# Hymba layer: HGRN scan heads, attention heads and an MLP

A Trainium2 kernel in Tile, and a series of changes to it. Each change is traced through the code, then its result is given.

`HT.load` brings in a transposed token tile and multiplies it by the norm gain `c.g1`. `HT.put` multiplies it by the per-token RMS factor `c.r1` and splits it into the F32R buffers `hi` and `lo`. `mm3` sums three products per contraction slice in PSUM, and `hgrn_proj` runs six token groups through it to make `g.v`, `g.f`, `g.q` and `g.gate`. `hgrn_tile` turns these into scan outputs and states; attention, the output projection and the MLP use the same split products. `weave` interleaves the generators, and the framework's dependency tracking sets the semaphores that order engines and DMAs on shared buffers.

## The inputs

The reference program's inputs, by name, type and shape:

~~~text
x_prompt: float32 [1, 2048, 1024]
x_sample: float32 [8, 16, 1024]
state_hgrn: float32 [1, 8, 4, 128, 128]
cache_k: float32 [1, 8, 256, 8, 64]
cache_v: float32 [1, 8, 256, 8, 64]
lb_param: float32 [1, 512]
norm1_g: float32 [1, 1024]
w_in: float32 [1, 1024, 3584]
hg_norm_g: float32 [1, 512]
rel_bias: float32 [1, 8, 257]
att_norm_g: float32 [1, 512]
w_out: float32 [1, 1024, 1024]
norm2_g: float32 [1, 1024]
w_up: float32 [1, 1024, 4096]
w_down: float32 [1, 4096, 1024]
final_norm_g: float32 [1024]
~~~

## The kernel

This version passes the check below. Parts that the changes do not touch are left out, as marked.

~~~python
from contextlib import ExitStack
import concourse.bass as bass
import concourse.tile as tile
from concourse import mybir
from concourse.masks import make_identity
from concourse._compat import with_exitstack
F32 = mybir.dt.float32
F32R = mybir.dt.float32r
BF16 = mybir.dt.bfloat16
U8 = mybir.dt.uint8
AF = mybir.ActivationFunctionType
ALU = mybir.AluOpType
PSUM = bass.MemoryType.PSUM
DRAM = bass.MemoryType.DRAM
P = 128
D = 1024
KT = D // P
NPT = 16
NTT = 17
HGH = 4
AH = 8
DFF = 4096
EPS = 1e-6
BIG = 1e30
WC = 256
GROUPS = [[0, 1, 16], [2, 3, 4], [5, 6, 7], [8, 9, 10], [11, 12, 13], [14, 15]]
GROUPS_M = [list(range(0, 6)), list(range(6, 12)), list(range(12, 17))]
TODO = [("p", 0), ("p", 1)]
for _g in range(2, len(GROUPS)):
    TODO += [("p", _g), ("o", range(3 * _g - 6, 3 * _g - 3))]
TODO.append(("o", range(12, 14)))
NV = 10
HN = KT * P * max(len(x) for x in GROUPS_M)
def splits(n):
    k = -(-n // 512)
    s = n // k
    return [(i * s, s) for i in range(k)]
LAG1, LAG = 18.0, 36.0
class Ctx:
    pass
def consts(c, pool):
    nc = c.nc
    c.ident = pool.tile([P, P], F32, name="ident")
    make_identity(nc, c.ident)
    c.ones = pool.tile([P, P], F32, name="ones")
    nc.gpsimd.memset(c.ones, 1.0)
    c.r1 = pool.tile([P, NTT], F32, name="r1")
    c.r1_known = set()
    c.mhalf = pool.tile([P, 8], F32, name="mhalf")
    nc.gpsimd.memset(c.mhalf, -0.5)
def gain_tile(c, pool, name, a):
    n = a.shape[-1]
    t = pool.tile([P, n], F32, name=name)
    c.nc.sync.dma_start(out=t, in_=a.broadcast_to([P, n]))
    return t
def gain_rows(c, t, a, ps_pool, tag):
    nc = c.nc
    n = a.shape[-1]
    nc.sync.dma_start(out=t[0:1, :], in_=a)
    def spread():
        for o in range(0, n, 512):
            ps = ps_pool.tile([P, 512], F32, tag=tag, name="grow_ps")
            nc.tensor.matmul(ps, c.ones[0:1, :], t[0:1, o:o + 512], start=True, stop=True)
            nc.scalar.copy(t[:, o:o + 512], ps)
    return spread
def rsq(c, ss, n, width, key="", r=None):
    nc = c.nc
    if r is None:
        r = c.small.tile([P, 8], F32, tag="r" + key, name="r", bufs=4)
    nc.gpsimd.tensor_scalar(out=r[:, :n], in0=ss, scalar1=1.0 / width, scalar2=EPS,
                            op0=ALU.mult, op1=ALU.add)
    nc.gpsimd.tensor_tensor(out=r[:, :n], in0=r[:, :n], in1=c.mhalf[:, :n], op=ALU.pow)
    return r
def sumsq(c, x, n, key=""):
    nc = c.nc
    junk = c.junk.tile([P, n], BF16, tag="junk" + key.replace("y", ""), name="junk")
    ss = c.small.tile([P, 1], F32, tag="ss" + key, name="ss", bufs=4)
    nc.scalar.activation(junk[:, :n], x, AF.Square, accum_out=ss)
    return ss
def rows(c, prompt, sample, t):
    return prompt[t * P:(t + 1) * P, :] if t < NPT else sample
def transpose_split(c, src, hi, lo, col, nk=KT):
    nc = c.nc
    for k0 in range(0, nk, 4):
        ps = c.ps_tx.tile([P, 4, P], F32, tag=c.ps_tx_tag, name="tx")
        for k in range(4):
            nc.tensor.transpose(ps[:, k, :], src[:, (k0 + k) * P:(k0 + k + 1) * P], c.ident)
        h = hi[:, k0:k0 + 4, col:col + P]
        nc.scalar.copy(h, ps)
        nc.vector.tensor_tensor(out=lo[:, k0:k0 + 4, col:col + P], in0=ps, in1=h.bitcast(F32),
                                op=ALU.subtract)
def norm_rows(c, x, g, out, key=""):
    r = rsq(c, sumsq(c, x, D, key), 1, D, key)
    c.nc.vector.scalar_tensor_tensor(out=out, in0=x, scalar=r[:, 0:1], in1=g,
                                     op0=ALU.mult, op1=ALU.mult)
def weave(a, na, b, nb):
    done = [0.0, 0.0]
    live = [True, True]
    turn = None
    idle = 0
    while any(live):
        i = turn if turn is not None else int(done[0] * nb > done[1] * na)
        turn = None
        if not live[i]:
            i = 1 - i
        try:
            w = next((a, b)[i])
        except StopIteration:
            live[i] = False
            continue
        if w is None:
            turn = 1 - i
            idle += 1
            if idle > 1 or not live[1 - i]:
                yield None
                idle = 0
        else:
            done[i] += w
            idle = 0
            yield w
def run(gen):
    for w in gen:
        assert w is not None
class HT:
    def __init__(self, c, tiles):
        self.c, self.tiles, self.next, self.ld = c, tiles, 0, []
        self.hi, self.lo = c.hT
    def ready(self):
        return True
    def pre(self, n=1):
        while n and len(self.ld) < len(self.tiles) and self.ready():
            self.ld.append(self.load(self.tiles[len(self.ld)]))
            n -= 1
    def add(self):
        j = self.next
        if j == len(self.tiles) or not self.ready():
            return
        self.next += 1
        self.pre(j + 1 - len(self.ld))
        self.put(self.ld[j], slice(j * P, (j + 1) * P))
        self.pre()
    def load(self, t):
        c, nc = self.c, self.c.nc
        first = t not in c.r1_known
        if first:
            token_scale(c, t, c.xfirst[t])
        xT = c.xin.tile([P, D], F32, tag="x", name="xT")
        nc.sync.dma_start(out=xT, in_=c.xT[t])
        xT = xT.rearrange("p (k t) -> p k t", k=KT)
        eng = nc.vector if first and t != NPT else nc.gpsimd
        eng.tensor_tensor(out=xT, in0=xT, in1=c.g1[:, :, None].broadcast_to([P, KT, P]), op=ALU.mult)
        rb = c.small.tile([P, P], F32, tag="rb", name="rb", bufs=3)
        nc.scalar.activation(rb, c.ones, AF.Copy, scale=c.r1[:, t:t + 1])
        return xT, rb
    def put(self, x, col):
        c, nc = self.c, self.c.nc
        xT, rb = x
        ps = c.ps_tx.tile([P, 4, P], F32, tag=c.ps_tx_tag, name="rT")[:, 0, :]
        nc.tensor.matmul(ps, rb, c.ident, start=True, stop=True)
        nc.vector.tensor_tensor(out=xT, in0=xT, in1=ps[:, None, :].broadcast_to([P, KT, P]), op=ALU.mult)
        h = self.hi[:, :, col]
        nc.scalar.copy(h, xT)
        nc.vector.tensor_tensor(out=self.lo[:, :, col], in0=xT, in1=h.bitcast(F32), op=ALU.subtract)
def token_scale(c, t, x):
    c.r1_known.add(t)
    rsq(c, sumsq(c, x, D), 1, D, r=c.r1[:, t:t + 1])
def token_scales(c, tiles):
    x = None
    for t in list(tiles) + [None]:
        if x is not None:
            token_scale(c, last, x)
        if t is not None:
            last, x = t, c.xst.tile([P, D], F32, tag="x", name="x")
            c.nc.scalar.dma_start(out=x, in_=rows(c, c.x_prompt, c.x_sample, t))
        yield
class OT(HT):
    def __init__(self, c, tiles, ready=lambda: True):
        super().__init__(c, tiles)
        self.ready = ready
    def load(self, t):
        c = self.c
        og = c.xin.tile([P, D], F32, tag="x", name="og")
        c.nc.sync.dma_start(out=og, in_=c.og[t * P:(t + 1) * P, :])
        return og
    def put(self, og, col):
        transpose_split(self.c, og, self.hi, self.lo, col.start)
def wpools(c, s, bufs, raws, xs):
    c.xin = s.enter_context(c.tc.tile_pool(reuse_waits="tile", name="xin", bufs=xs))
    c.junk = s.enter_context(c.tc.tile_pool(reuse_waits="tile", name="junk", bufs=1))
    c.wraw = s.enter_context(c.tc.tile_pool(reuse_waits="tile", name="wraw", bufs=raws))
    c.wsp = s.enter_context(c.tc.tile_pool(reuse_waits="tile", name="wsp", bufs=bufs))
RAW, PIECE = 1024, 512
class W:
    def __init__(self, c, w, ncol=WC, pool=None):
# ... lines 195 to 197 left out
        for r0 in range(0, w.shape[1], RAW):
            raw = c.wraw.tile([P, RAW], F32, tag="wraw", name="wraw")
            nc.sync.dma_start(out=raw, in_=w[:, r0:r0 + RAW])
            for o in range(0, RAW, PIECE):
                rw = raw[:, o:o + PIECE]
                hi = (pool or c.wsp).tile([P, PIECE], F32R, tag="whi", name="whi")
                lo = (pool or c.wsp).tile([P, PIECE], F32R, tag="wlo", name="wlo")
                nc.scalar.copy(hi, rw)
                nc.vector.tensor_tensor(out=lo, in0=rw, in1=hi.bitcast(F32), op=ALU.subtract)
                self.p.append(tuple(x.rearrange("p (k c) -> p k c", k=kp) for x in (hi, lo)))
    def hi(self, k, s):
        return self.p[k // self.kp][0][:, k % self.kp, s]
    def lo(self, k, s):
        return self.p[k // self.kp][1][:, k % self.kp, s]
def wseq(c):
    srcs = [(c.w_in[i], WC) for _ in GROUPS for i in (4, 2, 3, 0, 1, 5, 6, 7)]
    for kind, _ in TODO:
        srcs += [(c.w_in[i], WC) for i in (12, 8, 9, 10, 11, 13)] if kind == "p" else \
            [(c.w_out[i], WC) for i in range(D // WC)]
    for _ in GROUPS_M:
# ... lines 218 to 226 left out
def mm3(c, ps, pairs, parts=1):
    nc = c.nc
    n = len(pairs)
    for i, (lh, ll, rh, rl) in enumerate(pairs):
        nc.tensor.matmul(ps, lh, rh, start=(i == 0), stop=False)
        nc.tensor.matmul(ps, lh, rl, start=False, stop=False)
        nc.tensor.matmul(ps, ll, rh, start=False, stop=(i == n - 1))
        if (i + 1) % (n // parts) == 0 and i + 1 < n:
            yield
PARTS = 2
Y1, Y2 = 1.7, 1.7
def proj_fm(c, w, hT, n, parts=PARTS):
    hi, lo = hT.hi, hT.lo
    for f in range(WC // P):
        fs = slice(f * P, (f + 1) * P)
        for c0, cn in splits(n):
            ps = c.ps_mm.tile([P, 512], F32, tag="mm", name="mm")[:, :cn]
            cs = slice(c0, c0 + cn)
            for _ in mm3(c, ps, [(w.hi(k, fs), w.lo(k, fs), hi[:, k, cs], lo[:, k, cs]) for k in range(KT)], parts):
                yield f, cs, None
            yield f, cs, ps
def proj_tm(c, w, hT, js, parts=PARTS):
    hi, lo = hT.hi, hT.lo
    full = slice(0, WC)
    for j in js:
        ts = slice(j * P, (j + 1) * P)
        ps = c.ps_mm.tile([P, 512], F32, tag="mm", name="mm")[:, :WC]
        for _ in mm3(c, ps, [(hi[:, k, ts], lo[:, k, ts], w.hi(k, full), w.lo(k, full)) for k in range(KT)], parts):
            yield j, None
        yield j, ps
def fm_cost(cs):
    return 0.01 * (cs.stop - cs.start) / PARTS
TM_COST = 2.6 / PARTS
def lower_bound(c, pool):
    nc = c.nc
    a = pool.tile([P, 4], F32, name="lb_a")
    e = pool.tile([P, 4], F32, name="lb_e")
    c.lb = pool.tile([P, 4], F32, name="lb")
    c.lb1 = pool.tile([P, 4], F32, name="lb1")
    row = c.small.tile([P, P], F32, tag="rb", name="rb", bufs=3)[0:4, :]
    nc.sync.dma_start(out=row, in_=c.lb_param.rearrange("o (h p) -> (o h) p", p=P))
    ps = c.ps_tx.tile([P, 4, P], F32, tag=c.ps_tx_tag, name="lbT")[:, 0, :4]
    nc.tensor.transpose(ps, row, c.ident[0:4, 0:4])
    nc.vector.tensor_copy(a, ps)
    mx = pool.tile([P, 4], F32, name="lb_m")
    nc.vector.tensor_copy(mx, a)
    nc.vector.tensor_tensor(out=a, in0=a, in1=mx, op=ALU.subtract)
    nc.scalar.activation(e, a, AF.Exp)
    nc.vector.reciprocal(a, e)
    nc.vector.tensor_tensor(out=e, in0=e, in1=a, op=ALU.mult)
    nc.vector.tensor_tensor(out=c.lb, in0=e, in1=e, op=ALU.subtract)
    nc.vector.tensor_scalar(out=c.lb1, in0=c.lb, scalar1=-1.0, scalar2=1.0, op0=ALU.mult, op1=ALU.add)
def hgrn_proj(c, gs, start):
    nc = c.nc
    hT = start
    GMAX = max(len(x) for x in GROUPS) * P
    flat = c.qf
    b = c.h0p.tile([P, HN], F32, tag="h_lo", name="bias")
    c.bias = b[:, :AH * 640].rearrange("p (h k) -> p h k", h=AH)
    c.oa = b[:, AH * 640:AH * 640 + D]
    for gi, g in enumerate(gs):
        tiles = GROUPS[gi]
        n = len(tiles) * P
        nxt = None
        g.v = [c.hv.tile([P, 512], F32, tag="v", name="v") for _ in tiles]
        def tok(w, dst, ch, sig, done, pre=None):
            for j in range(len(tiles)):
                if pre:
                    pre()
                for _, ps in proj_tm(c, w, hT, [j]):
                    if ps is None:
                        yield TM_COST
                        continue
                    d = dst[j][:, ch * WC:(ch + 1) * WC]
                    if sig:
                        sg = c.sig.tile([P, 512], F32, tag="sig", name="sig")[:, :WC]
                        nc.scalar.activation(sg, ps, AF.Sigmoid)
                        nc.gpsimd.tensor_tensor(out=sg, in0=sg, in1=c.hgain[:, ch * WC:(ch + 1) * WC], op=ALU.mult)
                        nc.vector.tensor_tensor(out=d, in0=ps, in1=sg, op=ALU.mult)
                    else:
                        nc.scalar.copy(d, ps)
                    yield TM_COST
                done.append(j)
        w = next(c.ws)
        yield from tok(w, g.v, 0, False, [], pre=hT.add)
        scales = token_scales(c, GROUPS[gi + 1] if gi + 1 < len(gs) else [])
        o = 4 * GMAX * (gi % 2)
        g.q, g.f = (flat[:, x:x + HGH * GMAX].rearrange("p (h n) -> p h n", h=HGH)[:, :, :n]
                    for x in (2 * o, 2 * o + HGH * GMAX))
        for ch in range(2):
            w = next(c.ws)
            for f, cs, ps in proj_fm(c, w, hT, n):
                if ps is None:
                    yield fm_cost(cs)
                    continue
                h = ch * 2 + f
                sg = c.sig.tile([P, 512], F32, tag="sig", name="sig")[:, :cs.stop - cs.start]
                nc.scalar.activation(sg, ps, AF.Sigmoid)
                nc.vector.tensor_scalar(out=g.f[:, h, cs], in0=sg, scalar1=c.lb1[:, h:h + 1],
                                        scalar2=c.lb[:, h:h + 1], op0=ALU.mult, op1=ALU.add)
                next(scales, None)
                yield fm_cost(cs)
        if 1 <= gi <= 4:
            att_bias(c, 2 * gi - 2, 2)
        for ch in range(2):
            w = next(c.ws)
            for f, cs, ps in proj_fm(c, w, hT, n):
                if ps is None:
                    yield fm_cost(cs)
                    continue
                nc.scalar.copy(g.q[:, ch * 2 + f, cs], ps)
                next(scales, None)
                yield fm_cost(cs)
        g.fq = True
        if not gi:
            c.hgain_put()
        w = next(c.ws)
        yield from tok(w, g.v, 1, False, [])
        g.gate = [c.hv.tile([P, 512], F32, tag="gate", name="gate") for _ in tiles]
        for ch in range(2):
            w = next(c.ws)
            if ch:
                nxt = HT(c, GROUPS[(gi + 1) % len(gs)])
            fin = []
            for cost in tok(w, g.gate, ch, True, fin):
                if nxt and len(fin) > nxt.next:
                    nxt.add()
                    cost += 0.5
                yield cost
        g.ready = True
        hT = nxt
    yield from att_v(c, c.vt, GROUPS[0], hT)
    c.hT0 = hT
def hgrn_tile(c, g, j, t, seq):
    nc = c.nc
    sample = t == NPT
    ts = slice(j * P, (j + 1) * P)
    q, f = g.q[:, :, ts], g.f[:, :, ts]
    top = 16 if sample else P
    qp = c.hw.tile([P, HGH, P], F32, tag="qp", name="qp")
    ks = c.hw.tile([P, HGH, P], F32, tag="ks", name="ks")
    tp = c.hw.tile([P, HGH * P], F32, tag="tp", name="tp")
    sc = c.hw.tile([P, HGH, P], F32, tag="sc", name="sc")
    nc.vector.tensor_tensor(out=qp, in0=q, in1=f, op=ALU.mult)
    nc.scalar.activation(ks, f, AF.Copy, bias=1.0, scale=-1.0)
    ps = c.ps_sc.tile([P, HGH, P], F32, tag=f"sc{seq % 2}", name="ps_sc")
    for h in range(HGH):
        nc.tensor.matmul(ps[:, h, :], ks[:, h, :], q[:, h, :], start=True, stop=True)
    nc.vector.tensor_tensor(out=sc, in0=ps, in1=c.ident[:, None, :].broadcast_to([P, HGH, P]), op=ALU.mult)
    tcur, B, off, lev = f, 1, 0, 0
    while B < top:
        n2 = P // (2 * B)
        ps = c.ps_sc.tile([P, HGH, P], F32, tag=f"sc{seq % 2}", name="ps_sc")
        if B >= 32:
            for n in range(n2):
                s0, t0 = 2 * B * n, 2 * B * n + B
                for h in range(HGH):
                    nc.tensor.matmul(ps[s0:s0 + B, h, t0:t0 + B], ks[:, h, s0:s0 + B],
                                     qp[:, h, t0:t0 + B], start=True, stop=True)
                nc.scalar.copy(sc[s0:s0 + B, :, t0:t0 + B], ps[s0:s0 + B, :, t0:t0 + B])
        else:
            pc = ps.rearrange("p h t -> p (h t)")[:, :HGH * 64].rearrange("p (m b) -> p m b", b=B)
            up = qp.rearrange("p h (n two b) -> p h n two b", two=2, b=B)[:, :, :, 1, :]
            for h in range(HGH):
                nc.tensor.matmul(pc[:, h * n2:(h + 1) * n2, :], ks[:, h, :], up[:, h], start=True, stop=True)
            nc.vector.copy_predicated(sc.rearrange("p h (n two b) -> p (h n) two b", two=2, b=B)[:, :, 1, :],
                                      c.lmask[:, lev, :].rearrange("p (m b) -> p m b", b=B), pc)
# ... lines 394 to 414 left out
    ps = c.ps_st.tile([P, HGH, P], F32, tag="st", name="ps_kt")
    for h in range(HGH):
        nc.tensor.transpose(ps[:, h, :], ks[:, h, :], c.ident)
    kt = c.hw.tile([P, HGH, P], F32, tag="kt", name="kt", bufs=1)
    nc.scalar.copy(kt, ps)
    po = c.ps_o.tile([P, HGH, P], F32, tag="o", name="ps_o")
    vv = v.rearrange("p (h d) -> p h d", h=HGH)
    if not sample:
# ... lines 423 to 427 left out
        pst = c.ps_st.tile([P, HGH, P], F32, tag="st", name="ps_st")
# ... lines 429 to 439 left out
    else:
        for h in range(HGH):
            nc.tensor.matmul(po[:, h, :], sc[:, h, :], vv[:, h, :], start=True, stop=False)
            for b0 in range(0, 8, 4):
                s0 = c.smp.tile([P, 4, P], F32, tag="s0", name="s0")
                nc.sync.dma_start(out=s0, in_=c.state_in[b0:b0 + 4, h].rearrange("b k v -> k b v"))
                qm = c.qm[b0 // 4]
                nc.vector.tensor_copy(qm.rearrange("p (b x) -> p b x", x=144)[:, :, 16 * b0:16 * b0 + 16],
                                      qp[:, h, 16 * b0:16 * b0 + 64].rearrange("p (b x) -> p b x", b=4))
                vm = c.smp.tile([P, 4, P], F32, tag="vm", name="vm")
                nc.vector.tensor_tensor(out=vm, in0=vv[:, h, None, :].broadcast_to([P, 4, P]),
                                        in1=c.brow[:, b0:b0 + 4, None].broadcast_to([P, 4, P]), op=ALU.mult)
                for b in range(4):
                    nc.tensor.matmul(po[:, h, :], qm[:, b * P:(b + 1) * P], s0[:, b, :],
                                     start=False, stop=(b0 + b == 7))
                pst = c.ps_st.tile([P, HGH, P], F32, tag="st", name="ps_st")
                nc.tensor.matmul(pst, kt[:, h, :], vm, start=True, stop=True)
                for b in range(4):
                    nc.vector.scalar_tensor_tensor(out=s0[:, b, :], in0=s0[:, b, :],
                                                   scalar=tcur[:, h, b0 + b:b0 + b + 1], in1=pst[:, b, :],
                                                   op0=ALU.mult, op1=ALU.add)
                nc.sync.dma_start(out=c.o_ss[b0:b0 + 4, h].rearrange("b k v -> k b v"), in_=s0)
                yield 0.375
    ss = c.small.tile([P, 4], F32, tag="ss4", name="ss4", bufs=4)
    junk = c.junk.tile([P, P], BF16, tag="junkh", name="junk")
# ... lines 465 to 467 left out
    ob = c.ob.tile([P, 512], F32, tag="ob", name="ob")
    for h in range(HGH):
        hs = slice(h * P, (h + 1) * P)
        nc.vector.scalar_tensor_tensor(out=ob[:, hs], in0=po[:, h, :], scalar=r[:, h:h + 1], in1=gate[:, hs],
                                       op0=ALU.mult, op1=ALU.mult)
    nc.gpsimd.dma_start(out=c.og[t * P:(t + 1) * P, 0:512], in_=ob)
    c.seq += 1
    yield 2.0
def phase_hgrn(c):
    tc, nc = c.tc, c.nc
    with ExitStack() as s:
        def pool(name, bufs, **k):
            return s.enter_context(tc.tile_pool(reuse_waits="tile", name=name, bufs=bufs, **k))
# ... lines 481 to 487 left out
        c.ps_mm = pool("h_psmm", 2, space=PSUM)
        c.ps_tx, c.ps_tx_tag = pool("h_pstr", 2, space=PSUM), "tx"
        c.ps_sc = pool("h_pssc", 1, space=PSUM)
        c.ps_o = pool("h_pso", 1, space=PSUM)
        c.ps_st = pool("h_psst", 1, space=PSUM)
        c.state = cp.tile([P, HGH, P], F32, name="state")
        c.qf = c.h0p.tile([P, HN], F32, tag="h_hi", name="qf")
        c.xfirst = {}
        for j, t in enumerate(GROUPS[0]):
            c.xfirst[t] = c.qf[:, j * D:(j + 1) * D]
            nc.scalar.dma_start(out=c.xfirst[t], in_=rows(c, c.x_prompt, c.x_sample, t))
        hT = HT(c, GROUPS[0])
        hT.add()
        next(c.ws)
        hT.add()
        hT.add()
        lower_bound(c, cp)
        c.lmask = cp.tile([P, 5, HGH * 64], U8, name="lmask")
        mf = c.xst.tile([P, D], F32, tag="x", name="mf")[:, :5 * 64]
        nc.sync.dma_start(out=mf, in_=c.m_lev)
        nc.vector.tensor_copy(c.lmask.rearrange("p l (h t) -> p l h t", h=HGH),
                              mf.rearrange("p (l t) -> p l t", l=5)[:, :, None, :].broadcast_to([P, 5, HGH, 64]))
        c.brow = cp.tile([P, 8], F32, name="brow")
        nc.sync.dma_start(out=c.brow, in_=c.m_row)
        c.qm = [cp.tile([P, 4 * 144], F32, name=f"qm{i}") for i in range(2)]
        for x in c.qm:
            nc.gpsimd.memset(x, 0.0)
        c.hgain = cp.tile([P, 512], F32, name="hgain")
        c.hgain_put = gain_rows(c, c.hgain, c.hg_g, c.ps_tx, c.ps_tx_tag)
        gs = [Ctx() for _ in GROUPS]
        for g in gs:
            g.ready = g.fq = False
        def turn(act):
            while True:
                idle = True
                for x in list(act):
                    w = next(x, 0)
                    if w == 0:
                        act.remove(x)
                        return
                    if w is not None:
                        idle = False
                        yield w
                if idle:
                    yield None
        def scan():
            act, seq = [], 0
            c.seq = 0
            yield LAG1
            for g, tiles in zip(gs, GROUPS):
                while not g.fq:
                    yield None
                for j, t in enumerate(tiles):
                    if len(act) == 2:
                        yield from turn(act)
                    act.append(hgrn_tile(c, g, j, t, seq))
# ... lines 544 to 547 left out
def att_bias(c, h0, n):
    nc = c.nc
    b = c.bias[:, h0:h0 + n, :]
    nc.sync.dma_start(out=b, in_=c.bias_p[:, h0:h0 + n, :])
    nc.vector.tensor_scalar(out=b, in0=b, scalar1=-1.0, scalar2=None, op0=ALU.mult)
    nc.vector.memset(b[0:64, :, 576:640], BIG)
    nc.vector.memset(b[64:128, :, 0:64], BIG)
def att_finish(c, o, t):
    nc = c.nc
    r = rsq(c, sumsq(c, o, 512, "a"), 1, 512, "a")
    nc.vector.scalar_tensor_tensor(out=o, in0=o, scalar=r[:, 0:1], in1=c.again, op0=ALU.mult, op1=ALU.mult)
    nc.gpsimd.dma_start(out=c.og[t * P:(t + 1) * P, 512:1024], in_=o)
def att_group(c, g, tiles):
    nc = c.nc
    tiles = [t for t in tiles if t < NPT]
    oT = c.ob.tile([P, 3, 4, P], F32, tag="oT", name="oT", bufs=1)
    rs = [c.small.tile([P, AH], F32, tag=f"rsum{j}", name="rs") for j in range(len(tiles))]
    for ft in range(4):
        while g.nk <= ft or (ft >= 2 and not g.nv):
            yield None
        poT = c.ps_po.tile([P, 4, P], F32, tag="po", name="ps_oT")
        q, ql = g.q[ft]
        for j, i in enumerate(tiles):
# ... lines 571 to 577 left out
            Ss = [c.ps_s.tile([P, 2, 512], F32, tag="S", name="S") for _ in range(2)]
# ... lines 579 to 585 left out
            for e, S in enumerate(Ss):
                h = 2 * ft + e
                s = c.sp.tile([P, 640], F32, tag="s", name="s")
                m = c.small.tile([P, 1], F32, tag="m", name="m", bufs=4)
# ... lines 590 to 601 left out
            for e, (S, s) in enumerate(st):
                pt = c.pt.tile([P, 5, P], F32, tag="pt", name="pt")
# ... lines 604 to 618 left out
    for j, i in enumerate(tiles):
        ps = c.ps_po.tile([P, 4, P], F32, tag="po", name="tr")
        for ft in range(4):
            nc.tensor.transpose(ps[:, ft, :], oT[:, j, ft, :], c.ident)
        rr = c.small.tile([P, AH], F32, tag="rr", name="rr", bufs=3)
# ... lines 624 to 631 left out
def att_sample(c, qbd, kraw, vs):
    nc = c.nc
    bias = c.smp.tile([P, 272], F32, tag="sbias", name="sbias", bufs=1)
    nc.sync.dma_start(out=bias, in_=c.bias_s)
    nc.vector.tensor_scalar(out=bias, in0=bias, scalar1=-1.0, scalar2=None, op0=ALU.mult)
    oT = c.smp.tile([P, 4, P], F32, tag="oT", name="oT")
    pn = c.smp.tile([P, 8, P], F32, tag="pn", name="pn")
    for b in range(8):
        vc = c.smp.tile([P, 2, 512], F32, tag="vc", name="vc", bufs=2)
        kT = c.smp.tile([P, 4, 272], F32, tag="kT", name="kT", bufs=2)
# ... lines 642 to 644 left out
        S = c.ps_smp.tile([P, 512], F32, tag="sp", name="S")
# ... lines 646 to 648 left out
        s = c.smp.tile([P, 272], F32, tag="s", name="s")
        m = c.small.tile([P, 1], F32, tag="m", name="m", bufs=4)
        nc.vector.tensor_tensor_reduce(out=s[:, :272], in0=S[:, :272], in1=bias, scale=1.0, scalar=3e38,
                                       op0=ALU.add, op1=ALU.min, accum_out=m)
        rs = c.small.tile([P, 1], F32, tag="rs1", name="rs1", bufs=3)
        nc.scalar.activation(s[:, :272], s[:, :272], AF.Exp, bias=m, scale=-1.0, accum_out=rs)
        rr = c.small.tile([P, 1], F32, tag="rr1", name="rr1", bufs=3)
        nc.vector.reciprocal(rr, rs)
        pz = c.smp.tile([P, 3, P], F32, tag="pz", name="pz")
# ... lines 658 to 662 left out
        ps = c.ps_smp.tile([P, 4, P], F32, tag="sp", name="tr")
        for x in range(3):
            nc.tensor.transpose(ps[:, x, :], pz[:, x, :], c.ident)
        pt = c.smp.tile([P, 2, P], F32, tag="pt", name="pt")
        nc.vector.tensor_copy(pt, ps[:, :2, :])
        nc.scalar.copy(pn[:, b, :], ps[:, 2, :])
        po = c.ps_smp.tile([P, 4, P], F32, tag="sp", name="ps_os")[:, :, :32]
# ... lines 670 to 677 left out
    for ft in range(4):
        po = c.ps_smp.tile([P, 8, 32], F32, tag="sp", name="ps_on")
# ... lines 680 to 684 left out
    ps = c.ps_smp.tile([P, 4, P], F32, tag="sp", name="tr")
    for ft in range(4):
        nc.tensor.transpose(ps[:, ft, :], oT[:, ft, :], c.ident)
    o = c.smp.tile([P, 512], F32, tag="oa", name="oa")
# ... lines 689 to 693 left out
    def src(i):
        if i == len(todo):
            return None
        kind, g = todo[i]
        return HT(c, GROUPS[g]) if kind == "p" else OT(c, g, lambda: all(fin[t].fin for t in g))
# ... lines 699 to 721 left out
def out_tile(c, w, oT, j, t, cs):
    nc = c.nc
    y = c.yo.tile([P, WC], F32, tag="yo", name="yo")
    nc.sync.dma_start(out=y, in_=rows(c, c.x_prompt, c.x_sample, t)[:, cs])
    for _, ps in proj_tm(c, w, oT, [j]):
        if ps is None:
            yield TM_COST
    nc.vector.tensor_tensor(out=y, in0=ps, in1=y, op=ALU.add)
    nc.gpsimd.dma_start(out=c.x1[t * P:(t + 1) * P, cs], in_=y)
    yield TM_COST
def att_v(c, vt, tiles, hT):
    for t in tiles:
        pool = c.vp0 if len(vt) % NV < 3 else c.vp
        vt[t] = pool.tile([P, 512], F32, tag="vt", name="vt")
    w = next(c.ws)
    for j, t in enumerate(tiles):
        hT.add()
        for _, ps in proj_tm(c, w, hT, [j]):
            if ps is not None:
                c.nc.scalar.copy(vt[t][:, 0:WC], ps)
            yield TM_COST
def att_proj_group(c, gs, gi, vt, hT, nxt):
    nc = c.nc
    GMAX = max(len(x) for x in GROUPS) * P
# ... lines 746 to 756 left out
    for ch in range(2):
        w = next(c.ws)
        for f, cs, ps in proj_fm(c, w, hT, n):
# ... lines 760 to 763 left out
            q = c.qp_.tile([P, GMAX], F32R, tag="qd", name="qd")
            ql = c.qp_.tile([P, GMAX], F32R, tag="ql", name="ql")
# ... lines 766 to 769 left out
            if sample:
                qs = c.krp.tile([P, P], F32, tag="qs", name="qs", bufs=1)
# ... lines 772 to 774 left out
    for ch in range(2):
        w = next(c.ws)
        for f, cs, ps in proj_fm(c, w, hT, n):
# ... lines 778 to 781 left out
            raw = c.krp.tile([P, GMAX], F32, tag="kraw", name="kraw")[:, :n]
# ... lines 783 to 786 left out
            K = c.K[ft]
# ... lines 788 to 818 left out
def phase_att(c):
    tc, nc = c.tc, c.nc
    GMAX = max(len(x) for x in GROUPS) * P
    with ExitStack() as s:
        def pool(name, bufs, **k):
            return s.enter_context(tc.tile_pool(reuse_waits="tile", name=name, bufs=bufs, **k))
# ... lines 825 to 837 left out
        flat = c.h0p.tile([P, HN], F32R, tag="h_hi", name="K012")
        c.K = [flat[:, i * kw:(i + 1) * kw] for i in range(3)] + [cp.tile([P, kw], F32R, tag="K3", name="K3")]
        c.K = [x.rearrange("p (e n) -> p e n", e=2) for x in c.K]
        c.again = gain_tile(c, cp, "again", c.att_g)
        c.late = lambda: cp.tile([P, kw], F32, tag="K3", name="g2")[:, :D]
# ... lines 843 to 845 left out
        def att():
            yield LAG
            for g, tiles in zip(gs, GROUPS):
                yield from att_group(c, g, tiles)
        run(weave(att_proj(c, gs), 19.5, att(), 13.5))
def h_tiles(pool, g):
    g.hi, g.lo = (pool.tile([P, HN], F32R, tag=x, name=x).rearrange("p (k n) -> p k n", k=KT)
                  for x in ("h_hi", "h_lo"))
def prepare(c, tiles, g, ready=None, g2=None):
# ... lines 855 to 862 left out
    for j, t in enumerate(tiles):
        x2 = c.xin.tile([P, D], F32, tag="x", name="x2")
# ... lines 865 to 868 left out
def sample_mixer(c):
    tc, nc = c.tc, c.nc
    with ExitStack() as s:
        c.smp = s.enter_context(tc.tile_pool(reuse_waits="tile", name="s_smp", bufs=1))
        c.again = gain_tile(c, c.smp, "again", c.att_g)
        qbd = c.smp.tile([P, 4, 8, 32], F32, name="qbd")
        qs = c.smp.tile([P, 4, P], F32, name="qs")
        ksam = c.smp.tile([P, 4, P], F32, name="ksam")
        vsam = c.smp.tile([P, 512], F32, name="vsam")
# ... lines 878 to 886 left out
    with ExitStack() as s:
        op = s.enter_context(tc.tile_pool(reuse_waits="tile", name="s_oT", bufs=1))
        c.yo = s.enter_context(tc.tile_pool(name="s_yo", bufs=3))
        wp = s.enter_context(tc.tile_pool(name="s_w", bufs=4))
        o = OT(c, [14, 15, NPT])
        o.hi, o.lo = (op.tile([P, KT, 3 * P], F32R, name="sT_" + x) for x in ("hi", "lo"))
# ... lines 893 to 896 left out
def phase_mlp(c):
    tc, nc = c.tc, c.nc
    GMAX = max(len(g) for g in GROUPS_M) * P
    FC = WC
    with ExitStack() as s:
        def pool(name, bufs, **k):
            return s.enter_context(tc.tile_pool(reuse_waits="tile", name=name, bufs=bufs, **k))
# ... lines 904 to 913 left out
        def finish(t, y):
            norm_rows(c, y, gf, y, "y")
            nc.sync.dma_start(out=rows(c, c.y_p, c.y_s, t), in_=y)
        def mlp(tiles, g):
            n = len(tiles) * P
            ys = []
            for fc in range(DFF // FC):
                wu = next(c.ws)
                uh = up.tile([P, FC // P, GMAX], F32R, tag="uh", name="uh")
                ul = up.tile([P, FC // P, GMAX], F32R, tag="ul", name="ul")
                for f, cs, ps in proj_fm(c, wu, g, n, 1):
                    cn = cs.stop - cs.start
                    u2 = wp.tile([P, 384], F32, tag="u2", name="u2")[:, :cn]
# ... lines 927 to 935 left out
                if not fc:
                    for t in tiles:
                        y = yp.tile([P, D], F32, tag="y", name="y")
# ... lines 939 to 942 left out
                for j, y in enumerate(ys):
                    ts = slice(j * P, (j + 1) * P)
                    for dc, w in enumerate(wd):
                        ps = c.ps_mm.tile([P, 512], F32, tag="mm", name="mm")
# ... lines 947 to 959 left out
        def side():
            yield from sample_mixer(c)
            h_tiles(pool("m_h", 1), h1)
            yield from prepare(c, GROUPS_M[1], h1)
# ... lines 964 to 968 left out
def hymba_kernel(ctx, tc, x_prompt, x_sample, state_hgrn, cache_k, cache_v, lb_param, norm1_g, w_in,
# ... lines 970 to 980 left out
    def pool(name, bufs, **k):
        return ctx.enter_context(tc.tile_pool(reuse_waits="tile", name=name, bufs=bufs, **k))
# ... lines 983 to 986 left out
    c.og = dram.tile([NTT * P, D], F32, name="og") if dbg is None else dbg
    c.x1 = dram.tile([NTT * P, D], F32, name="x1")
    c.sq, c.sk = (dram.tile([4, P, P], F32, name=x) for x in ("sq", "sk"))
    c.sv = dram.tile([P, 512], F32, name="sv")
# ... lines 991 to 993 left out
    c.g1 = const.tile([P, KT], F32, name="g1")
# ... lines 995 to 997 left out
    with ExitStack() as s:
        c.vp0 = s.enter_context(tc.tile_pool(reuse_waits="tile", name="v0", bufs=3))
        hTp = s.enter_context(tc.tile_pool(reuse_waits="tile", name="hT", bufs=1))
        n = max(len(x) for x in GROUPS) * P
        c.hT = [hTp.tile([P, KT, n], F32R, name="hT_" + x) for x in ("hi", "lo")]
# ... lines 1003 to 1008 left out
_OUTS = [(2048, 1024), (128, 1024), (4, 128, 128), (512, 512), (512, 512),
# ... lines 1010 to 1043 left out
def kernel(**inputs):
# ... lines 1045 to 1049 left out
    for name, a in _layout(inputs):
        arrays["in_" + name] = a
        args.append(nc.dram_tensor("in_" + name, a.shape, mybir.dt.from_np(a.dtype), kind="ExternalInput").ap())
    for i, shape in enumerate(_OUTS):
        args.append(nc.dram_tensor(f"out_{i}", shape, F32, kind="ExternalOutput").ap())
# ... lines 1055 to 1062 left out
~~~

## The check

Each version is built for the chip and then run in the instruction-level simulator with its race detector on. The run must end, and the outputs must be finite and agree with the reference within bounds. A version can fail by a data race (a PSUM bank conflict among them), a semaphore race, a deadlock, NaN or inf, wrong values, a read of memory that it has not written, or a refusal by the build. The simulator fills memory that was never written with NaN and refuses most reads of bytes that still belong to an earlier tile. Tile gives a tile its slot at its first write; tiles of one tag take their slots in the order in which the code first writes them, while other ready work may be reordered; a deadlock over slots is found when the kernel is built.

## Change 1, to the kernel above

This one passes the check and is taken as given; some later changes start from it.

~~~diff
--- before.py
+++ after.py
@@ -147,8 +147,7 @@
         xT = c.xin.tile([P, D], F32, tag="x", name="xT")
         nc.sync.dma_start(out=xT, in_=c.xT[t])
         xT = xT.rearrange("p (k t) -> p k t", k=KT)
-        eng = nc.vector if first and t != NPT else nc.gpsimd
-        eng.tensor_tensor(out=xT, in0=xT, in1=c.g1[:, :, None].broadcast_to([P, KT, P]), op=ALU.mult)
+        nc.gpsimd.tensor_tensor(out=xT, in0=xT, in1=c.g1[:, :, None].broadcast_to([P, KT, P]), op=ALU.mult)
         rb = c.small.tile([P, P], F32, tag="rb", name="rb", bufs=3)
         nc.scalar.activation(rb, c.ones, AF.Copy, scale=c.r1[:, t:t + 1])
         return xT, rb
~~~

## Change 2, to the kernel above

This one passes the check and is taken as given; a later change starts from it.

~~~diff
--- before.py
+++ after.py
@@ -289,6 +289,8 @@
         n = len(tiles) * P
         nxt = None
         g.v = [c.hv.tile([P, 512], F32, tag="v", name="v") for _ in tiles]
+        def r1(j):
+            return c.r1[:, tiles[j]:tiles[j] + 1]
         def tok(w, dst, ch, sig, done, pre=None):
             for j in range(len(tiles)):
                 if pre:
~~~

## Change 3, on top of change 1

~~~diff
--- before.py
+++ after.py
@@ -45,7 +45,6 @@
     c.ones = pool.tile([P, P], F32, name="ones")
     nc.gpsimd.memset(c.ones, 1.0)
     c.r1 = pool.tile([P, NTT], F32, name="r1")
-    c.r1_known = set()
     c.mhalf = pool.tile([P, 8], F32, name="mhalf")
     nc.gpsimd.memset(c.mhalf, -0.5)
 def gain_tile(c, pool, name, a):
@@ -141,9 +140,6 @@
         self.pre()
     def load(self, t):
         c, nc = self.c, self.c.nc
-        first = t not in c.r1_known
-        if first:
-            token_scale(c, t, c.xfirst[t])
         xT = c.xin.tile([P, D], F32, tag="x", name="xT")
         nc.sync.dma_start(out=xT, in_=c.xT[t])
         xT = xT.rearrange("p (k t) -> p k t", k=KT)
@@ -160,8 +156,35 @@
         h = self.hi[:, :, col]
         nc.scalar.copy(h, xT)
         nc.vector.tensor_tensor(out=self.lo[:, :, col], in0=xT, in1=h.bitcast(F32), op=ALU.subtract)
+class RawHT(HT):
+    def load(self, t):
+        c = self.c
+        xT = c.xin.tile([P, D], F32, tag="x", name="xT")
+        c.nc.sync.dma_start(out=xT, in_=c.xT[t])
+        return xT.rearrange("p (k t) -> p k t", k=KT)
+    def put(self, xT, col):
+        c, nc = self.c, self.c.nc
+        for k in (slice(0, 4), slice(4, 8)):
+            x = xT[:, k, :]
+            nc.vector.tensor_tensor(out=x, in0=x, in1=c.g1[:, k, None].broadcast_to([P, 4, P]), op=ALU.mult)
+            h = self.hi[:, k, col]
+            nc.scalar.copy(h, x)
+            nc.vector.tensor_tensor(out=self.lo[:, k, col], in0=x, in1=h.bitcast(F32), op=ALU.subtract)
+    def put_next(self):
+        j = self.next
+        self.next += 1
+        self.put(self.ld[j], slice(j * P, (j + 1) * P))
+    def scale_rows(self, out):
+        c, nc = self.c, self.c.nc
+        n = len(self.tiles)
+        ps = c.ps_tx.tile([P, 4, P], F32, tag=c.ps_tx_tag, name="rT")
+        for j, t in enumerate(self.tiles):
+            rb = c.small.tile([P, P], F32, tag="rb", name="rb", bufs=3)
+            nc.scalar.activation(rb, c.ones, AF.Copy, scale=c.r1[:, t:t + 1])
+            nc.tensor.matmul(ps[:, j, :], rb, c.ident, start=True, stop=True)
+        self.rows = out
+        nc.scalar.copy(out.rearrange("p (a b) -> p a b", b=P), ps[:, :n, :])
 def token_scale(c, t, x):
-    c.r1_known.add(t)
     rsq(c, sumsq(c, x, D), 1, D, r=c.r1[:, t:t + 1])
 def token_scales(c, tiles):
     x = None
@@ -288,6 +311,8 @@
         n = len(tiles) * P
         nxt = None
         g.v = [c.hv.tile([P, 512], F32, tag="v", name="v") for _ in tiles]
+        def r1(j):
+            return c.r1[:, tiles[j]:tiles[j] + 1]
         def tok(w, dst, ch, sig, done, pre=None):
             for j in range(len(tiles)):
                 if pre:
@@ -299,15 +324,21 @@
                     d = dst[j][:, ch * WC:(ch + 1) * WC]
                     if sig:
                         sg = c.sig.tile([P, 512], F32, tag="sig", name="sig")[:, :WC]
-                        nc.scalar.activation(sg, ps, AF.Sigmoid)
+                        nc.scalar.activation(sg, ps, AF.Sigmoid, scale=1.0 if gi else r1(j))
                         nc.gpsimd.tensor_tensor(out=sg, in0=sg, in1=c.hgain[:, ch * WC:(ch + 1) * WC], op=ALU.mult)
-                        nc.vector.tensor_tensor(out=d, in0=ps, in1=sg, op=ALU.mult)
+                        if gi:
+                            nc.vector.tensor_tensor(out=d, in0=ps, in1=sg, op=ALU.mult)
+                        else:
+                            nc.vector.scalar_tensor_tensor(out=d, in0=ps, scalar=r1(j), in1=sg,
+                                                           op0=ALU.mult, op1=ALU.mult)
                     else:
-                        nc.scalar.copy(d, ps)
+                        nc.scalar.activation(d, ps, AF.Copy, scale=1.0 if gi else r1(j))
                     yield TM_COST
                 done.append(j)
         w = next(c.ws)
         yield from tok(w, g.v, 0, False, [], pre=hT.add)
+        if not gi:
+            hT.scale_rows(c.oa[:, :n])
         scales = token_scales(c, GROUPS[gi + 1] if gi + 1 < len(gs) else [])
         o = 4 * GMAX * (gi % 2)
         g.q, g.f = (flat[:, x:x + HGH * GMAX].rearrange("p (h n) -> p h n", h=HGH)[:, :, :n]
@@ -320,7 +351,11 @@
                     continue
                 h = ch * 2 + f
                 sg = c.sig.tile([P, 512], F32, tag="sig", name="sig")[:, :cs.stop - cs.start]
-                nc.scalar.activation(sg, ps, AF.Sigmoid)
+                if gi:
+                    nc.scalar.activation(sg, ps, AF.Sigmoid)
+                else:
+                    nc.vector.tensor_tensor(out=sg, in0=ps, in1=hT.rows[:, cs], op=ALU.mult)
+                    nc.scalar.activation(sg, sg, AF.Sigmoid)
                 nc.vector.tensor_scalar(out=g.f[:, h, cs], in0=sg, scalar1=c.lb1[:, h:h + 1],
                                         scalar2=c.lb[:, h:h + 1], op0=ALU.mult, op1=ALU.add)
                 next(scales, None)
@@ -333,7 +368,10 @@
                 if ps is None:
                     yield fm_cost(cs)
                     continue
-                nc.scalar.copy(g.q[:, ch * 2 + f, cs], ps)
+                if gi:
+                    nc.scalar.copy(g.q[:, ch * 2 + f, cs], ps)
+                else:
+                    nc.vector.tensor_tensor(out=g.q[:, ch * 2 + f, cs], in0=ps, in1=hT.rows[:, cs], op=ALU.mult)
                 next(scales, None)
                 yield fm_cost(cs)
         g.fq = True
@@ -491,15 +529,19 @@
         c.ps_st = pool("h_psst", 1, space=PSUM)
         c.state = cp.tile([P, HGH, P], F32, name="state")
         c.qf = c.h0p.tile([P, HN], F32, tag="h_hi", name="qf")
-        c.xfirst = {}
+        hT = RawHT(c, GROUPS[0])
+        hT.pre()
+        hT.put_next()
+        next(c.ws)
+        x = {}
         for j, t in enumerate(GROUPS[0]):
-            c.xfirst[t] = c.qf[:, j * D:(j + 1) * D]
-            nc.scalar.dma_start(out=c.xfirst[t], in_=rows(c, c.x_prompt, c.x_sample, t))
-        hT = HT(c, GROUPS[0])
-        hT.add()
-        next(c.ws)
-        hT.add()
-        hT.add()
+            x[t] = c.qf[:, j * D:(j + 1) * D]
+            nc.sync.dma_start(out=x[t], in_=rows(c, c.x_prompt, c.x_sample, t))
+            hT.pre()
+        for t in GROUPS[0]:
+            token_scale(c, t, x[t])
+            if hT.next < len(hT.tiles):
+                hT.put_next()
         lower_bound(c, cp)
         c.lmask = cp.tile([P, 5, HGH * 64], U8, name="lmask")
         mf = c.xst.tile([P, D], F32, tag="x", name="mf")[:, :5 * 64]
~~~

The change loads the first group's `hT` through a new `RawHT` with only `c.g1` applied, and applies `c.r1` to that group's projection outputs, per token in `tok` and through `hT.rows` elsewhere. Two things are to be checked: whether every consumer of the first group's projections applies `c.r1` exactly once, and whether the part of `c.oa` behind `hT.rows` keeps its values until the last `g.q` projection has read it.

`RawHT.put` multiplies by `c.g1` only, so each `ps` with `gi` 0 lacks `c.r1`. In `proj_tm` tokens are partitions: `r1(j)` scales `ps` once in the `Copy` to `g.v`, and for `g.gate` once inside `Sigmoid` and once in the product. In `proj_fm` tokens are columns: `g.f` and `g.q` each multiply `ps` once by `hT.rows[:, cs]`, where `rb` against `c.ident` put each token's factor on all partitions. `token_scale` runs for tiles 0, 1 and 16 before `gs` exists. Every later `hT` in `hgrn_proj`, `GROUPS[0]` for `att_v` included, is a plain `HT` whose `put` applies the factor; `token_scales` fills groups 1 to 5 in the four `next(scales, None)` calls of the `g.f` loops. Each consumer has the factor once.

`c.oa` starts at column 5120 of `b`, and `hT.rows` is its first 384 columns. `c.bias` ends at column 5119, and `att_bias` needs `1 <= gi <= 4`. `scan` starts no `hgrn_tile` until `g.fq`, set after the last `g.q` read, so the rows hold.

Verdict: it passes the check.

Result: the version passed the check.

## Change 4, on top of change 2

~~~diff
--- before.py
+++ after.py
@@ -302,11 +302,15 @@
                     d = dst[j][:, ch * WC:(ch + 1) * WC]
                     if sig:
                         sg = c.sig.tile([P, 512], F32, tag="sig", name="sig")[:, :WC]
-                        nc.scalar.activation(sg, ps, AF.Sigmoid)
+                        nc.scalar.activation(sg, ps, AF.Sigmoid, scale=1.0 if gi else r1(j))
                         nc.gpsimd.tensor_tensor(out=sg, in0=sg, in1=c.hgain[:, ch * WC:(ch + 1) * WC], op=ALU.mult)
-                        nc.vector.tensor_tensor(out=d, in0=ps, in1=sg, op=ALU.mult)
+                        if gi:
+                            nc.vector.tensor_tensor(out=d, in0=ps, in1=sg, op=ALU.mult)
+                        else:
+                            nc.vector.scalar_tensor_tensor(out=d, in0=ps, scalar=r1(j), in1=sg,
+                                                           op0=ALU.mult, op1=ALU.mult)
                     else:
-                        nc.scalar.copy(d, ps)
+                        nc.scalar.activation(d, ps, AF.Copy, scale=1.0 if gi else r1(j))
                     yield TM_COST
                 done.append(j)
         w = next(c.ws)
~~~

The change makes `tok` multiply the first group's `g.v` and `g.gate` projections by `r1(j)`, inside the sigmoid and on the outputs, and leaves the other groups as they were. Two things are to be checked: whether the column that `r1(j)` names is written before `tok` reads it, and whether each token's `c.r1` factor enters those outputs exactly once, counting what `HT.put` stores in `hi` and `lo`.

`phase_hgrn` calls `hT.add()` three times on `HT(c, GROUPS[0])`. Tiles 0, 1 and 16 are not yet in `c.r1_known`, so `load` runs `token_scale` for each, before `gs` exists. `r1(j)` names one of those three columns, so `tok` reads written values.

`HT.put` multiplies `xT` by `ps`, which holds each token's `c.r1` factor, and only then writes `hi` and `lo`. `proj_tm` takes a token slice of them as the stationary operand, so each row of its `ps` already carries that factor. `nc.scalar.activation(d, ps, AF.Copy, scale=1.0 if gi else r1(j))` applies it to `g.v` a second time. The factor is 1 only for a row of mean square `1 - EPS`.

For tile 16, `hgrn_tile` forms `vm` from `vv`, `pst` from `kt` and `vm`, adds `pst` to `s0`, and stores `s0` to `c.o_ss` with no norm between. Each sample state sums terms with the factor squared. `g.gate` has the same fault in sigmoid and product, but it enters `ob` and `c.og`, so `c.o_ss` shows the `g.v` fault alone.

Verdict: it gives wrong values.

Result: the version gave wrong values.

~~~text
output 0 (1, 2048, 1024): relative error 3.757e-03 (under 2e-2 is asked for); farthest at (0, 220, 259): 0.06399271637201309 for -0.08368159830570221
output 1 (8, 16, 1024): relative error 9.804e-03 (under 2e-2 is asked for); farthest at (0, 6, 879): -0.0008715313160791993 for 0.10746468603610992
output 2 (1, 1, 4, 128, 128): relative error 1.171e-06 (under 2e-2 is asked for); farthest at (0, 0, 2, 44, 121): -1.5046966075897217 for -1.504689335823059
output 3 (1, 1, 512, 8, 64): relative error 6.356e-07 (under 2e-2 is asked for); farthest at (0, 0, 493, 4, 37): 3.0760080814361572 for 3.076014518737793
output 4 (1, 1, 512, 8, 64): relative error 6.344e-07 (under 2e-2 is asked for); farthest at (0, 0, 340, 2, 50): 2.275658130645752 for 2.2756643295288086
[cut]
~~~

## Change 5, on top of change 3

~~~diff
--- before.py
+++ after.py
@@ -324,15 +324,11 @@
                     d = dst[j][:, ch * WC:(ch + 1) * WC]
                     if sig:
                         sg = c.sig.tile([P, 512], F32, tag="sig", name="sig")[:, :WC]
-                        nc.scalar.activation(sg, ps, AF.Sigmoid, scale=1.0 if gi else r1(j))
+                        nc.scalar.activation(sg, ps, AF.Sigmoid)
                         nc.gpsimd.tensor_tensor(out=sg, in0=sg, in1=c.hgain[:, ch * WC:(ch + 1) * WC], op=ALU.mult)
-                        if gi:
-                            nc.vector.tensor_tensor(out=d, in0=ps, in1=sg, op=ALU.mult)
-                        else:
-                            nc.vector.scalar_tensor_tensor(out=d, in0=ps, scalar=r1(j), in1=sg,
-                                                           op0=ALU.mult, op1=ALU.mult)
+                        nc.vector.tensor_tensor(out=d, in0=ps, in1=sg, op=ALU.mult)
                     else:
-                        nc.scalar.activation(d, ps, AF.Copy, scale=1.0 if gi else r1(j))
+                        nc.scalar.copy(d, ps)
                     yield TM_COST
                 done.append(j)
         w = next(c.ws)
~~~

The change makes `tok` treat the first group like the others, with a plain copy into `g.v` and a gate formed from `ps` and its sigmoid without `r1(j)`. Two things are to be checked: whether the first group's `ps` copied into `g.v` already carries each token's `c.r1` factor, and whether the `ps` used for `g.gate` carries it both inside the sigmoid and in the product.

In the version it starts from, the first group's `hi` and `lo` come from `RawHT.put`, which multiplies `xT` by `c.g1` and by nothing else. `mm3` only sums products of these with weights, so a token's row of `ps` lacks its `c.r1` factor. `scale_rows` writes the factors to `c.oa`, and only the `g.f` and `g.q` multiplies read `hT.rows`. `nc.scalar.copy(d, ps)` therefore stores `g.v` unnormalised for tiles 0, 1 and 16.

For `g.gate`, `nc.scalar.activation(sg, ps, AF.Sigmoid)` and the product of `ps` and `sg` read that same unscaled `ps`, so the factor is missing in both places.

Tile 16 is the sample. `hgrn_tile` multiplies `vv` by `c.brow` into `vm`, forms `pst` from `kt` and `vm`, adds it to `s0` times `tcur`, and sends `s0` to `c.o_ss`. `kt` and `tcur` come from `g.f`, which does carry the factor, and no norm follows. Each token's term in the sample states is off by 1 over its factor. The gate fault goes through `ob` to `c.og` and does not touch `c.o_ss`.

Verdict: it gives wrong values.

Result: the version gave wrong values.

~~~text
output 0 (1, 2048, 1024): relative error 3.742e-03 (under 2e-2 is asked for); farthest at (0, 220, 259): -0.22359606623649597 for -0.08368159830570221
output 1 (8, 16, 1024): relative error 9.704e-03 (under 2e-2 is asked for); farthest at (0, 6, 879): 0.2099384367465973 for 0.10746468603610992
output 2 (1, 1, 4, 128, 128): relative error 1.171e-06 (under 2e-2 is asked for); farthest at (0, 0, 2, 44, 121): -1.5046966075897217 for -1.504689335823059
output 3 (1, 1, 512, 8, 64): relative error 6.356e-07 (under 2e-2 is asked for); farthest at (0, 0, 493, 4, 37): 3.0760080814361572 for 3.076014518737793
output 4 (1, 1, 512, 8, 64): relative error 6.344e-07 (under 2e-2 is asked for); farthest at (0, 0, 340, 2, 50): 2.275658130645752 for 2.2756643295288086
[cut]
~~~

## Change 6, on top of change 1

~~~diff
--- before.py
+++ after.py
@@ -141,9 +141,6 @@
         self.pre()
     def load(self, t):
         c, nc = self.c, self.c.nc
-        first = t not in c.r1_known
-        if first:
-            token_scale(c, t, c.xfirst[t])
         xT = c.xin.tile([P, D], F32, tag="x", name="xT")
         nc.sync.dma_start(out=xT, in_=c.xT[t])
         xT = xT.rearrange("p (k t) -> p k t", k=KT)
~~~

The change removes from `HT.load` the `c.r1_known` test and the `token_scale` call that it guarded. Two things are to be checked: whether `token_scales` writes the `c.r1` columns of each later group before the `HT.load` that reads them, and whether the `c.r1` columns of `GROUPS[0]` are written before the activation that fills `rb` reads them.

`hgrn_proj` creates `token_scales(c, GROUPS[gi + 1] ...)` for each group but the last. Three tiles need four steps, because `token_scale` runs one step behind the DMA. Each `g.f` loop makes two chunks of two feature blocks with one split each (384 columns at most), hence four `next(scales, None)` calls. `nxt.add()` first loads the next group in the later gate loop, so the columns of groups 1 to 5 are written before `HT.load` reads them.

`GROUPS[0]` is `[0, 1, 16]`, and `hgrn_proj` never gives it to `token_scales`, since `gi + 1` starts at 1. `c.r1` is only requested in `consts`, with no memset beside it, unlike `c.ones` and `c.mhalf`. The removed call was the one place that passed `c.xfirst[t]` to `token_scale`; the DMAs into `c.xfirst` now have no reader.

`phase_hgrn` calls `hT.add()`, `pre` calls `load(0)`, and `nc.scalar.activation(rb, c.ones, AF.Copy, scale=c.r1[:, t:t + 1])` reads column 0 of `c.r1`, which nothing has written. Columns 1 and 16 follow in the same way.

Verdict: it reads memory that it has not written, or goes out of bounds.

Result: the version read memory that it had not written, or went out of bounds.

~~~text
RuntimeError: Attempt to read data for sbuf tensor r1_70 (id: 8) accessed memory that's uninitialized
~~~
